# A change to a kernel

A Trainium2 kernel in raw Bass. Each change is traced through the code before it is run; then its result is given, and at the end why.

## The inputs

From the reference program:

~~~python
D_MODEL = 1024
BATCH = 1
SEQ = 256
DEPTH = 2
GRID_W = 64
CTX_LEN = 256
HEAD_DIM = 64
ROPE_PAIRS_PER_AXIS = HEAD_DIM // 4
ROPE_THETA = 10000.0
EPS = 1e-6
Q_BLOCK = 128
NA_HEADS = 8
WIN_ROWS = 8
WIN_COLS = 16
GQA_HEADS = 8
GQA_KV_HEADS = 2
NA_W = NA_HEADS * HEAD_DIM
GQA_Q_W = GQA_HEADS * HEAD_DIM
GQA_KV_W = GQA_KV_HEADS * HEAD_DIM
AB_SPLITS = [NA_W, 2 * NA_W, 3 * NA_W, 3 * NA_W + GQA_Q_W, 3 * NA_W + GQA_Q_W + GQA_KV_W]
AB_IN = 3 * NA_W + GQA_Q_W + 2 * GQA_KV_W
AB_OUT = NA_W + GQA_Q_W
DIFF_HEADS = D_MODEL // (2 * HEAD_DIM)
DIFF_W = DIFF_HEADS * 2 * HEAD_DIM
DIFF_IN = 3 * DIFF_W
N_EXPERTS = 64
TOP_K = 8
D_EXPERT = D_MODEL // 4
ROUTED_SCALE = 2.5
MOE_BLOCK = 128
N_EVEN = (DEPTH + 1) // 2
N_ODD = DEPTH // 2
kernel_name = 'hybrid_na_gqa_diffattn_moe_dit'
_drawn_inputs = setup_inputs
def setup_inputs(seed: int = 0) -> dict:
    key = jax.random.key(seed)
    keys = jax.random.split(key, 29)
    D, E, F = D_MODEL, N_EXPERTS, D_EXPERT
    def normal(i, shape, scale):
        return jax.random.normal(keys[i], shape, jnp.float32) * scale
    def gain(i, shape):
        return 1.0 + normal(i, shape, 0.05)
    return {
        'x': normal(0, (BATCH, SEQ, D), 1.0),
        'c': normal(1, (BATCH, D), 1.0),
        'ctx': normal(2, (BATCH, CTX_LEN, D), 1.0),
        'c_ctx': normal(3, (D,), 1.0),
        'ada_w': normal(4, (DEPTH, D, 6 * D), 0.5 * D ** -0.5),
        'ada_b': normal(5, (DEPTH, 6 * D), 0.02),
        'norm_mix': gain(6, (DEPTH, D)),
        'norm_ffn': gain(7, (DEPTH, D)),
        'ab_w_in': normal(8, (N_EVEN, D, AB_IN), D ** -0.5),
        'ab_w_out': normal(9, (N_EVEN, AB_OUT, D), AB_OUT ** -0.5),
        'na_rpb': normal(10, (N_EVEN, NA_HEADS, 2 * WIN_ROWS - 1, 2 * WIN_COLS - 1), 0.05),
        'gqa_q_gain': gain(11, (N_EVEN, HEAD_DIM)),
        'gqa_k_gain': gain(12, (N_EVEN, HEAD_DIM)),
        'diff_w_in': normal(13, (N_ODD, D, DIFF_IN), D ** -0.5),
        'diff_w_out': normal(14, (N_ODD, DIFF_W, D), DIFF_W ** -0.5),
        'diff_lq1': normal(15, (N_ODD, HEAD_DIM), 0.1),
        'diff_lk1': normal(16, (N_ODD, HEAD_DIM), 0.1),
        'diff_lq2': normal(17, (N_ODD, HEAD_DIM), 0.1),
        'diff_lk2': normal(18, (N_ODD, HEAD_DIM), 0.1),
        'diff_sub_gain': gain(19, (N_ODD, 2 * HEAD_DIM)),
        'router_w': normal(20, (DEPTH, D, E), D ** -0.5),
        'router_bias': normal(21, (DEPTH, E), 0.01),
        'expert_w_gate': normal(22, (DEPTH, E, D, F), D ** -0.5),
        'expert_w_up': normal(23, (DEPTH, E, D, F), D ** -0.5),
        'expert_w_down': normal(24, (DEPTH, E, F, D), F ** -0.5),
        'shared_w_gate': normal(25, (DEPTH, D, F), D ** -0.5),
        'shared_w_up': normal(26, (DEPTH, D, F), D ** -0.5),
        'shared_w_down': normal(27, (DEPTH, F, D), F ** -0.5),
        'final_norm': gain(28, (D,)),
    }
def setup_inputs(seed=0):
    import zlib
    import numpy as np
    out = dict(_drawn_inputs(seed))
    spreads = {}
    factors = {'na_rpb': 8.0,
     'gqa_q_gain': 5.254,
     'gqa_k_gain': 6.732,
     'diff_lk1': 2.781,
     'diff_lk2': 3.674,
     'diff_sub_gain': 3.006}
    for name, (base, spread) in spreads.items():
        noise = np.random.default_rng([zlib.crc32(name.encode()), seed]).standard_normal(out[name].shape)
        drawn = base * np.exp(spread * noise) if base else spread * noise
        out[name] = jnp.asarray(drawn.astype(out[name].dtype))
    for name, factor in factors.items():
        out[name] = (out[name] * factor).astype(out[name].dtype)
    return out
~~~

## The kernel

This version passes the check below. Parts that the changes do not touch are left out, as marked.

~~~python
from contextlib import ExitStack
import numpy as np
import concourse.bass as bass
from concourse import mybir
F32 = mybir.dt.float32
BF16 = mybir.dt.bfloat16
I32 = mybir.dt.int32
ALU = mybir.AluOpType
ACT = mybir.ActivationFunctionType
AX = mybir.AxisListType.X
P = 128
D = 1024
KD = D // P
CTX = 256
LAT = 256
GRID_W = 64
WIN_COLS = 16
WIN_ROWS = 8
HEAD = 64
# ... lines 20 to 23 left out
DIFF_HEADS = 8
EPS = 1e-6
SCALE = HEAD ** -0.5
E = 64
# ... lines 28 to 31 left out
LAM_INIT = 0.8 - 0.6 * float(np.exp(-0.3))
STREAMS = 2
TILES = (CTX + LAT) // P
# ... lines 35 to 38 left out
REL = NA_ROWS + 2
ROPE = HEAD // 2
# ... lines 41 to 54 left out
UNITS = SLOTS // UNIT
BATCH = 4
# ... lines 57 to 61 left out
        assert sorted(set(rank for rank, _ in units)) == list(range(E)) and len(units) == sum(caps)
# ... lines 63 to 67 left out
        for u, (rank, _) in enumerate(self.units):
# ... lines 69 to 73 left out
        self.at = {rank: q for q, rank in enumerate(self.seq)}
# ... lines 75 to 80 left out
        for rank, _ in self.units[n * UNITS:(n + 1) * UNITS]:
# ... lines 82 to 100 left out
        places, at = {}, 0
# ... lines 102 to 145 left out
    for half in range(2):
# ... lines 147 to 174 left out
class Stage:
    def __init__(self, core, name):
        self.core, self.nc, self.name, self.sems = core, core.nc, name, []
        self.stack, self.sem_stack = ExitStack(), ExitStack()
        self.left_sems, self.left_stack = core.left
        self.cleared = not self.left_sems
    def __enter__(self):
        return self
    def sb(self, name, shape, dt=F32):
        return self.stack.enter_context(self.nc.sbuf_tensor(f"{self.name}_{name}", shape, dt))
    def sem(self, name):
        s = self.sem_stack.enter_context(self.nc.semaphore(f"{self.name}_{name}"))
        self.sems.append(s)
        return s
    def pool_sem(self, name):
        return self.nc.alloc_semaphore(f"{self.name}_{name}")
    def clear_left(self, sp):
        for s in self.left_sems:
            sp.sem_clear(s)
        self.cleared = True
    def __exit__(self, *a):
        if a[0] is None:
            assert self.cleared
            self.left_stack.close()
            self.core.left = self.sems, self.sem_stack
        self.stack.close()
class Chain:
    def __init__(self, eng, sem):
        self.eng, self.sem, self.n = eng, sem, 0
    def __call__(self, ins):
        self.n += 1
        ins.then_inc(self.sem, 1)
        self.eng.wait_ge(self.sem, self.n)
BLOCK = 512
# ... lines 209 to 216 left out
        for name, src in (("ada_first", ada[0][:, :, 0:2 * D]), ("ab_w_in", a["ab_w_in"][:, :, AB_FIRST * BLOCK:].rearrange("o (k p) n -> p (o k) n", p=P)),
                          ("ab_w_in_rest", a["ab_w_in"][:, :, 0:AB_FIRST * BLOCK].rearrange("o (k p) n -> p (o k) n", p=P)),
                          ("ada_rest", ada[0][:, :, 2 * D:]), ("ada1", ada[1]), ("ab_w_out", a["ab_w_out"].rearrange("o (k p) n -> p (o k) n", p=P)),
                          ("diff_w_kv", a["diff_w_in"][:, :, D:].rearrange("o (k p) n -> p (o k) n", p=P)),
                          ("diff_w_q", a["diff_w_in"][:, :, 0:D].rearrange("o (k p) n -> p (o k) n", p=P)),
                          ("diff_w_out", a["diff_w_out"].rearrange("o (k p) n -> p (o k) n", p=P))):
# ... lines 223 to 227 left out
    def feed(self, sp, upto, first, used=None):
# ... lines 229 to 236 left out
    def take(self, pe, n):
        pe.wait_ge(self.loaded[n % STREAM], 16 * (n // STREAM + 1))
        return self.at(n)
class Core:
    def __init__(self, nc, ctx, a):
        def sb(name, shape, dt=F32):
            return ctx.enter_context(nc.sbuf_tensor(name, shape, dt))
# ... lines 244 to 250 left out
        self.hT = sb("hT", [P, KD, TILES * P])
# ... lines 252 to 255 left out
        self.ps = ctx.enter_context(nc.psum_tensor("ps", [P, 8, 512], F32))
        self.xn = self.piece(0, 2)
    def c(self, name):
        return self.const[:, CONST[name][0]:CONST[name][1]]
# ... lines 260 to 267 left out
    def __init__(self, core, st, jobs, first, sum_banks, col_banks):
        self.core, self.jobs, self.first = core, jobs, first
        self.sum_banks, self.col_banks = sum_banks, col_banks
        self.part = st.sb("part", [P, 2, BLOCK])
        self.sums_ready, self.part_ready = st.sem("sums_ready"), st.sem("part_ready")
        self.colsum_ready, self.col_done = st.sem("colsum_ready"), st.sem("col_done")
# ... lines 274 to 276 left out
        core, nc = self.core, self.core.nc
# ... lines 278 to 280 left out
        bank = self.sum_banks[n % len(self.sum_banks)]
# ... lines 282 to 287 left out
        core, nc = self.core, self.core.nc
# ... lines 289 to 291 left out
        bank = self.col_banks[n % len(self.col_banks)]
# ... lines 293 to 300 left out
        bank = self.sum_banks[n % len(self.sum_banks)]
        self.core.nc.vector.tensor_copy(self.part[:, n % 2, :], self.core.ps[:, bank, :]).then_inc(self.part_ready, 1)
    def dve_take(self, dve, n):
        dve.wait_ge(self.colsum_ready, n + 1)
        layer, block = self.jobs[n]
        out = self.core.mod[:, layer].rearrange("p j s -> p (j s)")[:, 8 * block:8 * block + 8]
        self.core.nc.vector.tensor_copy(out, self.core.ps[:, self.col_banks[n % len(self.col_banks)],
                                                          0:8]).then_inc(self.col_done, 1)
    def dve_finish(self, dve, link):
        dve.wait_ge(self.col_done, len(self.jobs))
        for layer in sorted({l for l, _ in self.jobs}):
            self.dve_finish_layer(link, layer)
    def dve_finish_layer(self, link, layer):
        core, nc = self.core, self.core.nc
# ... lines 315 to 320 left out
        for which in range(2):
# ... lines 322 to 332 left out
        self.core, self.jobs, self.first, self.bank = core, jobs, first, bank
        part = st.sb("part", [P, 2, BLOCK])
        self.part = [part[:, 0, :], part[:, 1, :]] + [rows[:, i * BLOCK:(i + 1) * BLOCK] for i in range(2, PARTS)]
# ... lines 336 to 341 left out
        self.rows = {l: rows[:, i * BLOCK:(i + 1) * BLOCK] for i, l in enumerate(self.layers)}
    def pe_sums(self, pe, n):
        core, nc = self.core, self.core.nc
# ... lines 345 to 361 left out
        layer, _ = self.jobs[n]
        at = 8 * self.of[layer].index(n)
# ... lines 364 to 368 left out
        core, nc = self.core, self.core.nc
# ... lines 370 to 380 left out
        at, blocks = self.layers.index(layer), len(self.of[layer])
# ... lines 382 to 384 left out
        turned = self.core.ps[:, self.bank, 0:8 * blocks].rearrange("p (j n s) -> p j n s", j=4, s=STREAMS)
# ... lines 386 to 391 left out
    def __init__(self, core, st, tiles):
        self.core, self.tiles = core, tiles
        self.ss, self.rs = st.sb("ss", [P, TILES]), st.sb("rs", [P, 3, TILES])
        self.sq_ready, self.var_ready, self.root_ready = st.sem("sq"), st.sem("var"), st.sem("root")
        self.row_ready, self.inverse = st.sem("row"), st.sem("inverse")
# ... lines 397 to 399 left out
    def act_root(self, act, i):
        act.wait_ge(self.var_ready, i + 1)
        self.core.nc.scalar.activation(self.rs[:, 1, i:i + 1], self.rs[:, 0, i:i + 1],
                                       ACT.Sqrt).then_inc(self.root_ready, 1)
    def dve_rows(self, dve, i):
        nc, rs = self.core.nc, self.rs
# ... lines 406 to 418 left out
        rows = st.sb("rows", [P, P])
# ... lines 420 to 424 left out
        e_ready, silu_ready, rowsT, own = (st.sem(n) for n in ("e_ready", "silu_ready", "rowsT", "own"))
# ... lines 426 to 443 left out
            def _(act):
                act.wait_ge(cond_in, 32)
                nc.scalar.activation(tmp[:, 0, :], cond[:].rearrange("p s k -> p (s k)"), ACT.Exp,
                                     scale=-1.0).then_inc(e_ready, 1)
                for i in range(TILES):
                    act.wait_ge(x_in[i // 2], 16)
                    norm.act_square(act, i)
                    norm.act_root(act, i)
# ... lines 452 to 462 left out
                nc.tensor.transpose(core.ps[:, 6, 0:P], rows[:], core.c("ident")).then_inc(rowsT, 1)
# ... lines 464 to 483 left out
def norm_transpose(core, layer, which, streams, sync=None):
# ... lines 485 to 488 left out
        turned, taken = st.sem("turned"), [st.sem("taken_dve"), st.sem("taken_act")]
        items = [(i, s, k) for i, s in enumerate(streams) for k in range(KD)]
# ... lines 491 to 496 left out
            def _(sp):
                if sync:
                    sync(sp)
                st.clear_left(sp)
            @block.scalar
            def _(act):
                for n in range(1, len(items), 2):
                    act.wait_ge(turned, n + 1)
                    out, src, amp, shift = scaled(n)
                    nc.scalar.activation(out, src, ACT.Identity, scale=amp, bias=shift).then_inc(taken[1], 1)
            @block.tensor
            def _(pe):
                for n, (i, s, k) in enumerate(items):
                    if n >= 8:
                        pe.wait_ge(taken[n % 2], (n - 8) // 2 + 1)
                    for j in range(2):
                        mm = nc.tensor.transpose(core.ps[:, n % 8, j * P:(j + 1) * P],
                                                 xn[:, 2 * i + j, k * P:(k + 1) * P], core.c("ident"))
                    mm.then_inc(turned, 1)
            @block.vector
            def _(dve):
                for n in range(0, len(items), 2):
                    dve.wait_ge(turned, n + 1)
                    out, src, amp, shift = scaled(n)
                    nc.vector.tensor_scalar(out, src, amp, shift, ALU.mult, ALU.add).then_inc(taken[0], 1)
def rotate(nc, link, pairs, tmp, cos, sin):
    heads = pairs.shape[1]
# ... lines 524 to 533 left out
class QKNorm:
    ITEMS = [("q", c) for c in range(4)] + [("k", g) for g in range(GQA_KV)]
    def __init__(self, core, st, a, w):
        self.core, self.a, self.w = core, a, w
        self.gain = st.sb("gain", [P, 2, HEAD])
        self.sq = st.sb("sq", [P, TILES, GQA_HEADS * HEAD])
# ... lines 540 to 543 left out
        self.gains_in, self.own = st.sem("gains_in"), st.sem("own")
        self.var_ready, self.root_ready = st.sem("var_ready"), st.sem("root_ready")
        self.qk_ready, self.turned = st.sem("qk_ready"), st.sem("turned")
        self.taken = [st.sem("taken_dve"), st.sem("taken_act")]
# ... lines 548 to 550 left out
    def act_root(self, act):
        nc = self.core.nc
        act.wait_ge(self.var_ready, 1)
        nc.scalar.activation(self.ss[:, 2, :], self.ss[:, 1, :], ACT.Sqrt)
        nc.scalar.activation(self.sk[:, 2, :], self.sk[:, 1, :], ACT.Sqrt).then_inc(self.root_ready, 1)
    def place(self, n):
        kind, c = self.ITEMS[n]
        return (self.w.qbT if kind == "q" else self.w.kbT)[:, c, :], self.core.ps[:, n, :]
    def act_take(self, act):
        for n in range(1, len(self.ITEMS), 2):
            act.wait_ge(self.turned, n + 1)
            self.core.nc.scalar.copy(*self.place(n)).then_inc(self.taken[1], 1)
    def dve_take(self, dve):
        for n in range(0, len(self.ITEMS), 2):
            dve.wait_ge(self.turned, n + 1)
            self.core.nc.vector.tensor_copy(*self.place(n)).then_inc(self.taken[0], 1)
    def dve_norm(self, dve):
        core, nc = self.core, self.core.nc
        gain, sq, ss, sk, tmp, kdup = self.gain, self.sq, self.ss, self.sk, self.tmp, self.kdup
        q, k = self.w.qb, self.w.kvb[:, :, 0:GQA_KV * HEAD]
        link = Chain(dve, self.own)
# ... lines 572 to 602 left out
    def pe_turn(self, pe):
        nc = self.core.nc
        pe.wait_ge(self.qk_ready, 1)
        for n, (kind, c) in enumerate(self.ITEMS):
            for t in range(TILES):
                src = self.w.qb[:, t, c * P:(c + 1) * P] if kind == "q" else \
                    self.kdup[:, t, c].rearrange("p u d -> p (u d)")
                mm = nc.tensor.transpose(self.core.ps[:, n, t * P:(t + 1) * P], src, self.core.c("ident"))
            mm.then_inc(self.turned, 1)
# ... lines 612 to 614 left out
    rows = 2 * WIN_ROWS - 1
# ... lines 616 to 619 left out
        summed, taken = st.sem("summed"), st.sem("taken")
        blocks = [3, 4, 0, 1, 2]
        items = [(b, j) for b in blocks for j in range(4)]
        qk = QKNorm(core, st, a, w)
        def target(b, j):
            if b < 2:
                return (w.qaT, w.kaT)[b][:, j, :]
            return w.kvb[:, j, :] if b == 4 else (w.va, w.qb)[b - 2][:, j, :]
        with nc.Block() as block:
            @block.sync
            def _(sp):
                qk.load(sp)
                core.stream.feed(sp, core.stream.end["ab_w_in_rest"] + STREAM, first, lambda b: (summed, 4 * b + 4))
                st.clear_left(sp)
# ... lines 634 to 668 left out
            def _(dve):
                dve.wait_ge(taken, 8)
                qk.dve_norm(dve)
                qk.dve_take(dve)
            @block.scalar
            def _(act):
                for n, (b, j) in enumerate(items):
                    if n == 8:
                        qk.act_root(act)
                    act.wait_ge(summed, n + 1)
                    nc.scalar.activation(target(b, j), core.ps[:, n % 8, 0:widths[b]], ACT.Copy,
                                         scale=SCALE if b == 0 else 1.0).then_inc(taken, 1)
                qk.act_take(act)
def attend_even(core, w):
    nc = core.nc
    with Stage(core, "attn0") as st:
# ... lines 685 to 688 left out
        scored, max_ready, exp_ready, recip_ready = (
            st.sem(n) for n in ("scored", "max_ready", "exp_ready", "recip_ready"))
        norm_pool, norm_act = st.sem("norm_pool"), st.sem("norm_act")
        turned, pT_ready, summed, out_done = st.sem("turned"), st.sem("pT_ready"), st.sem("summed"), st.sem("out_done")
        own, rest_own = st.sem("own"), st.sem("rest_own")
        items = [(2 * c + e, s, i) for c in range(HEADS // 2) for s in range(STREAMS) for i in range(2) for e in range(2)]
# ... lines 695 to 719 left out
        with nc.Block() as block:
            @block.sync
            def _(sp):
                core.stream.feed(sp, core.stream.end["ab_w_out"], rest.first, rest.used)
                st.clear_left(sp)
# ... lines 725 to 780 left out
            def _(dve):
                def take_max(n):
# ... lines 783 to 785 left out
                    bank = 2 * (n // 2 % 2) + n % 2
# ... lines 787 to 818 left out
            def _(act):
# ... lines 820 to 824 left out
                def exp(n):
                    nk = keys(items[n][1])
                    bank = 2 * (n // 2 % 2) + n % 2
# ... lines 828 to 830 left out
                def scale(n):
# ... lines 832 to 835 left out
                    nc.scalar.activation(pn[:, n % 4, 0:nk], p[:, n % 4, 0:nk], ACT.Copy,
                                         scale=mx[:, n % 4, 3:4]).then_inc(norm_act, 1)
# ... lines 838 to 851 left out
            def _(pool):
                for n in (n for n in range(len(items)) if n % 3 != 2):
                    nk = keys(items[n][1])
                    pool.wait_ge(recip_ready, n + 1)
                    if n >= 4:
# ... lines 857 to 863 stand in the diff
    with Stage(core, f"out{layer}") as st:
        diag = st.sb("diag", [P, len(streams), KD, P])
        grow = st.sb("grow", [P, len(streams), D])
# ... lines 867 to 869 left out
        score = core.pool[:, 1, D:D + NT * E]
        diag_ready, spread, gates_ready = st.sem("diag_ready"), st.sem("spread"), st.sem("gates_ready")
        summed, added, own = st.sem("summed"), st.sem("added"), st.sem("own")
        ffn_diag, ffn_spread, ffn_taken = st.sem("ffn_diag"), st.sem("ffn_spread"), st.sem("ffn_taken")
        turned, h_dve, h_act = st.sem("turned"), st.sem("h_dve"), st.sem("h_act")
        paired, pair_taken, logits = st.sem("paired"), st.sem("pair_taken"), st.sem("logits")
# ... lines 876 to 881 stand in the diff
            t = tiles[i]
            return (core.hT[:, k, t * P:(t + 1) * P],
                    core.ps[:, turn_bank(i) + k // 4, (k % 4) * P:(k % 4 + 1) * P],
                    core.amp[:, layer, 1, t // 2, k:k + 1], core.shift_column(layer, 1, t // 2, k))
        with nc.Block() as block:
            @block.sync
            def _(sp):
                sw.load(sp)
                st.clear_left(sp)
            @block.tensor
            def _(pe):
# ... lines 893 to 925 left out
                def pair_of(i):
                    t = tiles[i]
                    if i == 0:
                        pe.wait_ge(sw.rw_in, 16)
# ... lines 930 to 939 left out
                def fold(i):
                    if i == 0:
                        pe.wait_ge(sw.table_in, 16)
                    pe.wait_ge(pair_taken, i + 1)
# ... lines 944 to 949 stand in the diff
                    for k in range(KD):
                        mm = nc.tensor.matmul(core.ps[:, n % 2, :], core.hT[:, k, oT_at(t)], wo[:, k, :],
# ... lines 952 to 976 left out
            def _(dve):
                def take_h(i):
                    dve.wait_ge(turned, 2 * i + 1)
                    for k in range(4):
                        out, src, amp, shift = h_part(i, k)
                        ins = nc.vector.tensor_scalar(out, src, amp, shift, ALU.mult, ALU.add)
                    ins.then_inc(h_dve, 1)
                def take_pair(i):
                    dve.wait_ge(paired, i + 1)
                    if i >= 2:
# ... lines 987 to 997 stand in the diff
                                          core.ps[:, 6:8, :]).then_inc(gates_ready, 1)
                for n, (t, half) in enumerate(items):
                    if n == 1:
                        for i, s in enumerate(streams):
                            for k in range(KD):
                                ins = nc.vector.tensor_scalar(diag[:, i, k, :], core.c("ident"),
# ... lines 1004 to 1008 left out
                    nc.vector.tensor_tensor(prod[:, n % 2, :], core.ps[:, n % 2, :],
                                            grow[:, streams.index(t // 2), cols], ALU.mult).then_inc(own, 1)
                    dve.wait_ge(own, n + 1)
# ... lines 1012 to 1027 left out
            def _(act):
                def take_h(i):
                    act.wait_ge(turned, 2 * i + 2)
                    for k in range(4, KD):
                        out, src, amp, shift = h_part(i, k)
                        ins = nc.scalar.activation(out, src, ACT.Identity, scale=amp, bias=shift)
                    ins.then_inc(h_act, 1)
                def take_ffn(i):
# ... lines 1036 to 1041 stand in the diff
                    norm.act_root(act, i)
                    if i >= 1:
# ... lines 1044 to 1051 left out
class EvenBuffers:
    def __init__(self, core, stack):
        nc = core.nc
        def sb(name, shape):
            return stack.enter_context(nc.sbuf_tensor(name, shape, F32))
# ... lines 1057 to 1060 left out
        self.rpb_rows = nc.dram_tensor("rpb_rows", (NA_HEADS * (2 * WIN_ROWS - 1), P), F32, kind="Internal").ap()
# ... lines 1062 to 1067 left out
class SharedWeights:
    def __init__(self, core, stack, a, layer):
        nc = core.nc
        def sb(name, shape):
            return stack.enter_context(nc.sbuf_tensor(f"{name}{layer}", shape, F32))
        self.a, self.layer = a, layer
# ... lines 1074 to 1081 left out
        a, layer = self.a, self.layer
# ... lines 1083 to 1088 left out
class Routing:
    def __init__(self, core, stack, a, layer, tiles, out):
# ... lines 1091 to 1095 left out
        self.ffn_gate = stack.enter_context(nc.sbuf_tensor(f"ffn_gate{layer}", [P, len(self.streams), D], F32))
# ... lines 1097 to 1116 left out
def feed_forward(core, r, sw, final_norm):
    nc = core.nc
    plan, layer, tiles = r.plan, r.layer, r.tiles
    U, R, W = plan.U, plan.R, plan.W
# ... lines 1121 to 1910 left out
def combine_project(core, r, w):
    nc = core.nc
    COLS = BLOCK
# ... lines 1914 to 1916 left out
    with Stage(core, "mix1") as st:
# ... lines 1918 to 1934 left out
        with nc.Block() as block:
# ... lines 1936 to 1981 left out
            def _(dve):
                link = Chain(dve, own)
                for t in range(TILES):
# ... lines 1985 to 2005 left out
                    nc.vector.tensor_scalar(rs[:, 0, t:t + 1], ss[:, t:t + 1], 1.0 / D, EPS, ALU.mult,
                                            ALU.add).then_inc(var_ready, 1)
                    dve.wait_ge(root_ready, t + 1)
# ... lines 2009 to 2011 left out
                    dve.wait_ge(turned, 2 * t + 1)
                    for k in range(4):
                        out, src, amp, shift = h_part(t, k)
# ... lines 2015 to 2017 left out
                def turn_pairs(x, t):
                    cos = core.c("cos")[:, (t - 2) * ROPE:(t - 1) * ROPE]
                    sin = core.c("sin")[:, (t - 2) * ROPE:(t - 1) * ROPE]
                    rotate(nc, link, x.rearrange("p (h r two) -> p h r two", r=ROPE, two=2), tmp, cos, sin)
                for t in (2, 3):
                    dve.wait_ge(kv_taken, kv * t + 2)
                    turn_pairs(w.k[:, t, :], t)
                for n in range(kv * TILES, len(items)):
                    t, b = items[n]
# ... lines 2027 to 2035 stand in the diff
                    act.wait_ge(x_ready, t + 1)
                    nc.scalar.activation(xn[:, t, :], core.x[:, t, :], ACT.Square,
                                         accum_out=ss[:, t:t + 1]).then_inc(sq_ready, 1)
                    act.wait_ge(var_ready, t + 1)
                    nc.scalar.activation(rs[:, 1, t:t + 1], rs[:, 0, t:t + 1], ACT.Sqrt).then_inc(root_ready, 1)
                def take_h(t):
                    act.wait_ge(turned, 2 * t + 2)
                    for k in range(4, KD):
                        out, src, amp, shift = h_part(t, k)
# ... lines 2045 to 2049 left out
                for t in range(TILES):
                    for b in range(kv):
                        if t + 1 < TILES and b == 1:
                            square(t + 1)
                        if t + 1 < TILES and b == kv - 1:
                            take_h(t + 1)
                        n = kv * t + b
# ... lines 2057 to 2115 stand in the diff
        p = st.sb("p", [P, 4, 2, KEYS])
        pd = st.sb("pd", [P, 2, KEYS])
        pT = st.sb("pT", [P, 2, 4, P])
        mx = st.sb("mx", [P, 4, 2, 2])
        sm = st.sb("sm", [P, 4, 4])
# ... lines 2121 to 2135 stand in the diff
                def score(n):
# ... lines 2137 to 2142 stand in the diff
                                              w.kT[base:base + HEAD, h, :], start=True, stop=True)
                    mm.then_inc(scored, 1)
                def turn(n):
# ... lines 2146 to 2151 left out
                    mm.then_inc(turned, 1)
                def weigh(n):
# ... lines 2154 to 2156 left out
                        pe.wait_ge(o_taken, n - 1)
                    for kt in range(4):
# ... lines 2159 to 2169 stand in the diff
            def _(act):
                def exps(n):
# ... lines 2172 to 2177 left out
                    ins.then_inc(exp_ready, 1)
                def take_turned(n):
                    act.wait_ge(turned, n + 1)
                    if n >= 2:
                        act.wait_ge(summed, n - 1)
                    nc.scalar.copy(pT[:, n % 2].rearrange("p k q -> p (k q)"), core.ps[:, 2 + n % 2, :]).then_inc(pT_ready, 1)
                def square_out(n):
                    act.wait_ge(o_taken, n + 1)
                    if n >= 2:
                        act.wait_ge(o_squared, n - 1)
                    h, t = items[n]
# ... lines 2189 to 2203 stand in the diff
                                            ALU.mult, ALU.mult).then_inc(scaled, 1)
            @block.vector
            def _(dve):
                def take_max(n):
                    dve.wait_ge(scored, n + 1)
                    if n >= 4:
                        dve.wait_ge(exp_ready, n - 3)
                    nc.vector.tensor_reduce(mx[:, n % 4, 0, :], core.ps[:, sc(n):sc(n) + 2, :], AX, ALU.max).then_inc(max_own, 1)
                    dve.wait_ge(max_own, n + 1)
                    nc.vector.tensor_scalar(mx[:, n % 4, 1, :], mx[:, n % 4, 0, :], -1.0, None, ALU.mult).then_inc(max_ready, 1)
                def recip(n):
                    dve.wait_ge(exp_ready, n + 1)
                    nc.vector.reciprocal(sm[:, n % 4, 2:4], sm[:, n % 4, 0:2]).then_inc(recip_ready, 1)
                def mix(n):
                    dve.wait_ge(scaled, n + 1)
                    if n >= 2:
                        dve.wait_ge(turned, n - 1)
                    nc.vector.scalar_tensor_tensor(out=pd[:, n % 2, :], in0=p[:, n % 4, 0, :], scalar=sm[:, n % 4, 2:3],
                                                   in1=p[:, n % 4, 1, :], op0=ALU.mult, op1=ALU.add).then_inc(mixed, 1)
                def take_out(n):
# ... lines 2224 to 2229 stand in the diff
                    if 1 <= n < N + 1:
# ... lines 2231 to 2298 stand in the diff
        modulation(core, a)
        w = OddBuffers(core)
        with ExitStack() as stack:
            r = Routing(core, stack, a, 0, list(range(TILES)), None)
            layer_even(core, a)
            with ExitStack() as weights:
                sw = SharedWeights(core, weights, a, 0)
                project_out(core, 0, "ab_w_out", r.tiles, lambda t: slice(t * P, (t + 1) * P), r.ffn_gate, sw)
                feed_forward(core, r, sw, a["final_norm"])
# ... lines 2308 to 2317 stand in the diff
        "diff_sub_gain", "router_w", "router_bias", "expert_w_gate", "expert_w_up", "expert_w_down",
        "shared_w_gate", "shared_w_up", "shared_w_down", "final_norm"]
_OUT = (1, LAT, D)
# ... lines 2321 to 2333 left out
~~~

## The check

Each version is built for the chip and then run in the instruction-level simulator with its race detector on. The run must end, and the outputs must be finite and agree with the reference within bounds. A version can fail by a data race, a semaphore race, a deadlock, NaN or inf, wrong values, a read of memory that it has not written, or a refusal by the build. The simulator fills memory that was never written with NaN and refuses most reads of bytes that still belong to an earlier tile. The race detector takes semaphore waits and drains, with what follows from them, as order. Queue order serves between TensorE's matmuls and transposes, except in the row-tile case below; on another engine it does not order a compute instruction's write after an earlier compute instruction's read, whatever the distance. It also counts as data races, when nothing orders them, two engines on one PSUM bank and 32-partition quadrant, reads included; two matmuls from different row tiles of one tiling mode into one bank and quadrant; and two Pool instructions in which different Q7 cores both read or both write the same 16 partitions, the cores being counted from each operand's start partition. A wait on an engine's compute instruction covers its earlier compute instructions. Most reads of SBUF or PSUM bytes last written under another tensor's name are refused, padding included.

## Change 1, to the kernel above

~~~diff
--- before.py
+++ after.py
@@ -857,7 +857,7 @@
                         pool.wait_ge(turned, n - 3)
                     nc.gpsimd.tensor_scalar(pn[:, n % 4, 0:nk], p[:, n % 4, 0:nk], mx[:, n % 4, 3:4], None,
                                             ALU.mult).then_inc(norm_pool, 1)
-def project_out(core, layer, which_w, tiles, oT_at, ffn_gate, sw):
+def project_out(core, layer, which_w, tiles, oT_at, ffn_gate, sw, heads=None):
     nc = core.nc
     streams = sorted({t // 2 for t in tiles})
     NT = len(tiles)
@@ -876,6 +876,7 @@
         first = core.stream.start[which_w]
         items = [(t, half) for t in tiles for half in range(2)]
         norm = RowNorm(core, st, tiles)
+        late = HeadNorm(core, st, heads, 1, (4, 5)) if heads else None
         turn_bank = lambda i: 4 + 2 * (i % 2)
         ffn_bank = lambda i: 0 if i == len(streams) - 1 else 6
         def h_part(i, k):
@@ -944,6 +945,9 @@
                     nc.tensor.matmul(core.ps[:, 2, 2 * P + i * E:2 * P + (i + 1) * E], pair[:, i % 2, :], sw.t("fold"),
                                      start=True, stop=True).then_inc(logits, 1)
                 for n, (t, half) in enumerate(items):
+                    if late and n == 2:
+                        late.pe_turn(pe)
+                        late.wait_taken(pe)
                     wo = core.stream.take(pe, first + half)
                     if n >= 2:
                         pe.wait_ge(added, n - 1)
@@ -987,11 +991,15 @@
                         dve.wait_ge(logits, i - 1)
                     nc.vector.tensor_copy(pair[:, i % 2, :],
                                           core.ps[:, 2, (i % 2) * P:(i % 2 + 1) * P]).then_inc(pair_taken, 1)
+                if late:
+                    late.dve_var(dve)
                 for i, s in enumerate(streams):
                     for k in range(KD):
                         ins = nc.vector.tensor_scalar(diag[:, i, k, :], core.c("ident"),
                                                       core.gate_column(layer, 0, s, k), None, ALU.mult)
                     ins.then_inc(diag_ready, 1)
+                if late:
+                    late.dve_rows(dve)
                 for i, s in enumerate(streams):
                     dve.wait_ge(spread, i + 1)
                     nc.vector.tensor_copy(grow[:, i, :].rearrange("p (h c) -> p h c", h=2),
@@ -1036,6 +1044,10 @@
                     act.wait_ge(ffn_spread, i + 1)
                     nc.scalar.copy(ffn_gate[:, i, :].rearrange("p (h c) -> p h c", h=2),
                                    core.ps[:, ffn_bank(i):ffn_bank(i) + 2, :]).then_inc(ffn_taken, 1)
+                if late:
+                    late.act_root(act)
+                    late.act_take(act, 0)
+                    late.act_take(act, 1)
                 for i in range(NT):
                     act.wait_ge(added, 2 * i + 2)
                     norm.act_square(act, i)
@@ -2027,9 +2039,9 @@
                     dve.wait_ge(summed, n + 1)
                     nc.vector.tensor_scalar(w.q[:, t - 2, (b - kv) * COLS:(b - kv + 1) * COLS], core.ps[:, n % 6, :],
                                             SCALE, None, ALU.mult).then_inc(q_taken, 1)
-                    if b == kv + 1:
+                    if b == kv + 1 and t == 2:
                         dve.wait_ge(q_taken, n - kv * TILES + 1)
-                        turn_pairs(w.q[:, t - 2, :], t)
+                        turn_pairs(w.q[:, 0, :], t)
             @block.scalar
             def _(act):
                 def square(t):
@@ -2057,59 +2069,55 @@
                         act.wait_ge(summed, n + 1)
                         out = (w.k, w.v)[b // 2][:, t, (b % 2) * COLS:(b % 2 + 1) * COLS]
                         nc.scalar.copy(out, core.ps[:, n % 6, :]).then_inc(kv_taken, 1)
-def turn_odd(core, a, w):
-    nc = core.nc
-    with Stage(core, "turn1") as st:
-        lam = st.sb("lam", [P, 4, HEAD])
-        dots = st.sb("dots", [P, 4])
-        lam_in, own = st.sem("lam_in"), st.sem("own")
-        dots_ready, exps_ready = st.sem("dots_ready"), st.sem("exps_ready")
-        turned, taken = st.sem("turned"), [st.sem("taken_dve"), st.sem("taken_act")]
-        items = [("k", c, 0) for c in range(KD)] + [("k", c, 1) for c in range(KD)] + [("q", c, 1) for c in range(KD)]
-        def target(kind, c, s):
-            return w.kT[:, c, s * CTX:(s + 1) * CTX] if kind == "k" else w.qT[:, c, :]
-        with nc.Block() as block:
-            @block.sync
-            def _(sp):
-                for i, name in enumerate(("diff_lq1", "diff_lk1", "diff_lq2", "diff_lk2")):
-                    sp.dma_start(lam[:, i, :], a[name].to_broadcast([P, HEAD])).then_inc(lam_in, 16)
-                sp.dma_start(w.sub_gain[:], a["diff_sub_gain"].to_broadcast([P, 2 * HEAD])).then_inc(lam_in, 16)
-                st.clear_left(sp)
-            @block.tensor
-            def _(pe):
-                for n, (kind, c, s) in enumerate(items):
-                    if n >= 8:
-                        pe.wait_ge(taken[n % 2], (n - 8) // 2 + 1)
-                    for j in range(2):
-                        src = w.k[:, 2 * s + j] if kind == "k" else w.q[:, j]
-                        mm = nc.tensor.transpose(core.ps[:, n % 8, j * P:(j + 1) * P], src[:, c * P:(c + 1) * P],
-                                                 core.c("ident"))
-                    mm.then_inc(turned, 1)
-            @block.scalar
-            def _(act):
-                for n in range(1, len(items), 2):
-                    act.wait_ge(turned, n + 1)
-                    nc.scalar.copy(target(*items[n]), core.ps[:, n % 8, 0:CTX]).then_inc(taken[1], 1)
-                act.wait_ge(dots_ready, 1)
-                nc.scalar.activation(dots[:, 2:4], dots[:, 0:2], ACT.Exp).then_inc(exps_ready, 1)
-            @block.vector
-            def _(dve):
-                link = Chain(dve, own)
-                def take(n):
-                    dve.wait_ge(turned, n + 1)
-                    nc.vector.tensor_copy(target(*items[n]), core.ps[:, n % 8, 0:CTX]).then_inc(taken[0], 1)
-                for n in range(0, len(items), 2):
-                    take(n)
-                dve.wait_ge(lam_in, 16 * 5)
-                for i in range(2):
-                    link(nc.vector.tensor_tensor(lam[:, 2 * i, :], lam[:, 2 * i, :], lam[:, 2 * i + 1, :], ALU.mult))
-                    ins = nc.vector.tensor_reduce(dots[:, i:i + 1], lam[:, 2 * i, :], AX, ALU.add)
-                ins.then_inc(dots_ready, 1)
-                link(nc.vector.tensor_scalar(w.sub_gain[:], w.sub_gain[:], 1.0 - LAM_INIT, None, ALU.mult))
-                dve.wait_ge(exps_ready, 1)
-                link(nc.vector.tensor_tensor(dots[:, 0:1], dots[:, 3:4], dots[:, 2:3], ALU.subtract))
-                link(nc.vector.tensor_scalar(w.neg_lam[:], dots[:, 0:1], -LAM_INIT, None, ALU.add))
-def attend_odd(core, w):
+class HeadNorm:
+    def __init__(self, core, st, w, t, banks):
+        self.core, self.w, self.t, self.banks = core, w, t, banks
+        self.rs = st.sb(f"head_rs{t}", [P, 3, DIFF_HEADS])
+        self.rows = core.pool[:, 4, t * D:(t + 1) * D]
+        self.var_ready, self.root_ready, self.inverse, self.rows_ready, self.turned = (
+            st.sem(f"head_{n}{t}") for n in ("var", "root", "inverse", "rows", "turned"))
+        self.taken = [st.sem(f"head_taken{t}_{half}") for half in range(2)]
+    def dve_var(self, dve):
+        H = DIFF_HEADS
+        self.core.nc.vector.tensor_scalar(self.rs[:, 0, :], self.w.o_sq[:, self.t * H:(self.t + 1) * H], 1.0 / P, EPS,
+                                          ALU.mult, ALU.add).then_inc(self.var_ready, 1)
+    def act_root(self, act):
+        act.wait_ge(self.var_ready, 1)
+        self.core.nc.scalar.activation(self.rs[:, 1, :], self.rs[:, 0, :], ACT.Sqrt).then_inc(self.root_ready, 1)
+    def dve_rows(self, dve):
+        nc, H = self.core.nc, DIFF_HEADS
+        dve.wait_ge(self.root_ready, 1)
+        nc.vector.reciprocal(self.rs[:, 2, :], self.rs[:, 1, :]).then_inc(self.inverse, 1)
+        dve.wait_ge(self.inverse, 1)
+        for half in range(2):
+            h = slice(half * H // 2, (half + 1) * H // 2)
+            scale = self.rs[:, 2, h].rearrange("p (h o) -> p h o", o=1).to_broadcast([P, H // 2, P])
+            nc.vector.tensor_tensor(self.rows.rearrange("p (h d) -> p h d", d=P)[:, h], self.w.o[:, self.t, h, :], scale,
+                                    ALU.mult).then_inc(self.rows_ready, 1)
+    def pe_turn(self, pe):
+        nc = self.core.nc
+        for half in range(2):
+            pe.wait_ge(self.rows_ready, half + 1)
+            for i in range(4):
+                at = (4 * half + i) * P
+                mm = nc.tensor.transpose(self.core.ps[:, self.banks[half], i * P:(i + 1) * P], self.rows[:, at:at + P],
+                                         self.core.c("ident"))
+            mm.then_inc(self.turned, 1)
+    def place(self, half):
+        return (self.core.hT[:, 4 * half:4 * half + 4, self.t * P:(self.t + 1) * P],
+                self.core.ps[:, self.banks[half], :].rearrange("p (h q) -> p h q", q=P))
+    def dve_take(self, dve, half):
+        dve.wait_ge(self.turned, half + 1)
+        out, src = self.place(half)
+        self.core.nc.vector.tensor_scalar(out, src, self.w.gain[:, 0:1], None, ALU.mult).then_inc(self.taken[half], 1)
+    def act_take(self, act, half):
+        act.wait_ge(self.turned, half + 1)
+        out, src = self.place(half)
+        self.core.nc.scalar.activation(out, src, ACT.Copy, scale=self.w.gain[:, 0:1]).then_inc(self.taken[half], 1)
+    def wait_taken(self, eng):
+        for half in range(2):
+            eng.wait_ge(self.taken[half], 1)
+def attend_odd(core, a, w):
     nc = core.nc
     KEYS = CTX + LAT
     with Stage(core, "attn1") as st:
@@ -2121,15 +2129,34 @@
         sq = st.sb("sq", [P, 2, P])
         o_squared = st.sem("o_squared")
         sc = lambda n: (0, 6)[n % 2]
+        lam = st.sb("lam", [P, 4, HEAD])
+        dots = st.sb("dots", [P, 4])
+        lam_in, own, dots_ready, exps_ready = (st.sem(n) for n in ("lam_in", "own", "dots_ready", "exps_ready"))
+        lam_ready = st.sem("lam_ready")
+        parts_turned, part_taken, rotated, last_q = (
+            st.sem(n) for n in ("parts_turned", "part_taken", "rotated", "last_q"))
+        head_norm = HeadNorm(core, st, w, 0, (0, 1))
+        def part(n):
+            if n < 2 or n >= KD + 2:
+                t, half = (0, n) if n < 2 else (1, n - KD - 2)
+                return [w.q[:, t, (4 * half + i) * P:(4 * half + i + 1) * P] for i in range(4)], \
+                    w.qT[:, 4 * half:4 * half + 4, t * P:(t + 1) * P]
+            return [w.k[:, i, (n - 2) * P:(n - 1) * P] for i in range(4)], w.kT[:, n - 2, :]
+        def part_bank(n):
+            return n if n < 8 else n - 6
+        PARTS_ODD = KD + 4
         names = ("scored", "max_own", "max_ready", "exp_ready", "recip_ready", "scaled", "mixed", "turned",
                  "pT_ready", "summed", "o_taken")
         (scored, max_own, max_ready, exp_ready, recip_ready, scaled, mixed, turned, pT_ready, summed,
          o_taken) = (st.sem(n) for n in names)
-        items = [(h, t) for h in range(DIFF_HEADS) for t in range(2)]
+        items = [(h, t) for t in range(2) for h in range(DIFF_HEADS)]
         N = len(items)
         with nc.Block() as block:
             @block.sync
             def _(sp):
+                for i, name in enumerate(("diff_lq1", "diff_lk1", "diff_lq2", "diff_lk2")):
+                    sp.dma_start(lam[:, i, :], a[name].to_broadcast([P, HEAD])).then_inc(lam_in, 16)
+                sp.dma_start(w.gain[:], a["diff_sub_gain"].rearrange("o p -> p o")).then_inc(lam_in, 16)
                 st.clear_left(sp)
             @block.tensor
             def _(pe):
@@ -2137,6 +2164,12 @@
                     h, t = items[n]
                     if n >= 2:
                         pe.wait_ge(exp_ready, n - 1)
+                    if n == 0:
+                        pe.wait_ge(part_taken, KD)
+                    elif n == 1:
+                        pe.wait_ge(part_taken, KD + 2)
+                    elif n == DIFF_HEADS:
+                        pe.wait_ge(last_q, 2)
                     for c in range(2):
                         base = HEAD * c
                         mm = nc.tensor.matmul(core.ps[:, sc(n) + c, :], w.qT[base:base + HEAD, h, t * P:(t + 1) * P],
@@ -2159,11 +2192,24 @@
                         mm = nc.tensor.matmul(core.ps[:, 4 + n % 2, 0:P], pT[:, n % 2, kt, :],
                                               w.v[:, kt, h * P:(h + 1) * P], start=kt == 0, stop=kt == 3)
                     mm.then_inc(summed, 1)
+                for n in range(PARTS_ODD):
+                    if n >= 8:
+                        pe.wait_ge(part_taken, n - 5)
+                    if n == KD + 2:
+                        pe.wait_ge(rotated, 1)
+                    for i, src in enumerate(part(n)[0]):
+                        mm = nc.tensor.transpose(core.ps[:, part_bank(n), i * P:(i + 1) * P], src, core.c("ident"))
+                    mm.then_inc(parts_turned, 1)
                 for n in range(N + 4):
                     if n < N:
                         score(n)
                     if 3 <= n < N + 3:
+                        if n == 3:
+                            pe.wait_ge(last_q, 2)
                         turn(n - 3)
+                    if n == N + 3:
+                        pe.wait_ge(exp_ready, N)
+                        head_norm.pe_turn(pe)
                     if 4 <= n:
                         weigh(n - 4)
             @block.scalar
@@ -2189,15 +2235,26 @@
                     at = DIFF_HEADS * t + h
                     nc.scalar.activation(sq[:, n % 2, :], w.o[:, t, h, :], ACT.Square,
                                          accum_out=w.o_sq[:, at:at + 1]).then_inc(o_squared, 1)
+                for n in range(KD + 2):
+                    act.wait_ge(parts_turned, n + 1)
+                    out, bank = part(n)[1], core.ps[:, part_bank(n), :]
+                    nc.scalar.copy(out, bank.rearrange("p (h q) -> p h q", q=P) if n < 2 else bank).then_inc(part_taken, 1)
+                act.wait_ge(dots_ready, 1)
+                nc.scalar.activation(dots[:, 2:4], dots[:, 0:2], ACT.Exp).then_inc(exps_ready, 1)
                 for n in range(N + 5):
                     if n < N:
                         exps(n)
                     if 3 <= n < N + 3:
                         take_turned(n - 3)
+                    if n == N:
+                        head_norm.act_root(act)
                     if 5 <= n:
                         square_out(n - 5)
+                    if n == N + 3:
+                        head_norm.act_take(act, 1)
             @block.gpsimd
             def _(pool):
+                pool.wait_ge(lam_ready, 2)
                 for n in range(N):
                     pool.wait_ge(recip_ready, n + 1)
                     nc.gpsimd.tensor_scalar(p[:, n % 4, 1, :], p[:, n % 4, 1, :], sm[:, n % 4, 3:4], w.neg_lam[:, 0:1],
@@ -2224,6 +2281,25 @@
                     h, t = items[n]
                     dve.wait_ge(summed, n + 1)
                     nc.vector.tensor_copy(w.o[:, t, h, :], core.ps[:, 4 + n % 2, 0:P]).then_inc(o_taken, 1)
+                link = Chain(dve, own)
+                dve.wait_ge(lam_in, 16 * 5)
+                for i in range(2):
+                    link(nc.vector.tensor_tensor(lam[:, 2 * i, :], lam[:, 2 * i, :], lam[:, 2 * i + 1, :], ALU.mult))
+                    ins = nc.vector.tensor_reduce(dots[:, i:i + 1], lam[:, 2 * i, :], AX, ALU.add)
+                ins.then_inc(dots_ready, 1)
+                nc.vector.tensor_scalar(w.gain[:], w.gain[:], 1.0 - LAM_INIT, None, ALU.mult).then_inc(lam_ready, 1)
+                dve.wait_ge(lam_ready, 1)
+                rotate(nc, link, w.q[:, 1, :].rearrange("p (h r two) -> p h r two", r=ROPE, two=2),
+                       core.x[:, 0:2, :].rearrange("p i (j c) -> p (i j) c", j=2),
+                       core.c("cos")[:, ROPE:2 * ROPE], core.c("sin")[:, ROPE:2 * ROPE])
+                dve.sem_inc(rotated, 1)
+                for n in range(KD + 2, PARTS_ODD):
+                    dve.wait_ge(parts_turned, n + 1)
+                    nc.vector.tensor_copy(part(n)[1], core.ps[:, part_bank(n), :].rearrange("p (h q) -> p h q", q=P)
+                                          ).then_inc(last_q, 1)
+                dve.wait_ge(exps_ready, 1)
+                link(nc.vector.tensor_tensor(dots[:, 0:1], dots[:, 3:4], dots[:, 2:3], ALU.subtract))
+                nc.vector.tensor_scalar(w.neg_lam[:], dots[:, 0:1], -LAM_INIT, None, ALU.add).then_inc(lam_ready, 1)
                 for n in range(N + 5):
                     if n < N:
                         take_max(n)
@@ -2231,68 +2307,33 @@
                         recip(n - 1)
                     if 2 <= n < N + 2:
                         mix(n - 2)
+                    if n == DIFF_HEADS + 5:
+                        dve.wait_ge(o_squared, DIFF_HEADS)
+                        head_norm.dve_var(dve)
+                    if n == N + 2:
+                        head_norm.dve_rows(dve)
                     if 5 <= n:
                         take_out(n - 5)
-def norm_heads(core, w):
-    nc = core.nc
-    H = DIFF_HEADS
-    with Stage(core, "subnorm") as st:
-        sq = st.sb("sq", [P, 2 * H, 2 * HEAD])
-        rs = st.sb("rs", [P, 4, 2 * H])
-        own, var_ready, root_ready, o_ready, turned, taken = (
-            st.sem(n) for n in ("own", "var_ready", "root_ready", "o_ready", "turned", "taken"))
-        o = w.o[:].rearrange("p t h d -> p (t h) d")
-        with nc.Block() as block:
-            @block.sync
-            def _(sp):
-                st.clear_left(sp)
-            @block.vector
-            def _(dve):
-                link = Chain(dve, own)
-                nc.vector.tensor_scalar(rs[:, 1, :], w.o_sq[:], 1.0 / P, EPS, ALU.mult, ALU.add).then_inc(var_ready, 1)
-                dve.wait_ge(root_ready, 1)
-                link(nc.vector.reciprocal(rs[:, 3, :], rs[:, 2, :]))
-                for t in range(2):
-                    for h in range(H):
-                        n = t * H + h
-                        ins = nc.vector.scalar_tensor_tensor(out=sq[:, n, :], in0=o[:, n, :], scalar=rs[:, 3, n:n + 1],
-                                                             in1=w.sub_gain[:], op0=ALU.mult, op1=ALU.mult)
-                    ins.then_inc(o_ready, 1)
-                for n in range(4):
-                    dve.wait_ge(turned, n + 1)
-                    t, half = n // 2, n % 2
-                    nc.vector.tensor_copy(core.hT[:, 4 * half:4 * half + 4, t * P:(t + 1) * P],
-                                          core.ps[:, n, :].rearrange("p (h q) -> p h q", q=P)).then_inc(taken, 1)
-            @block.scalar
-            def _(act):
-                act.wait_ge(var_ready, 1)
-                nc.scalar.activation(rs[:, 2, :], rs[:, 1, :], ACT.Sqrt).then_inc(root_ready, 1)
-            @block.tensor
-            def _(pe):
-                for n in range(4):
-                    pe.wait_ge(o_ready, n // 2 + 1)
-                    for i in range(4):
-                        mm = nc.tensor.transpose(core.ps[:, n, i * P:(i + 1) * P], sq[:, 4 * n + i, :], core.c("ident"))
-                    mm.then_inc(turned, 1)
+                    if n == N + 3:
+                        head_norm.dve_take(dve, 0)
 class OddBuffers:
     def __init__(self, core):
         self.nc = core.nc
         self.k, self.v = core.piece(0, 2), core.piece(2, 2)
         self.q = core.pool[:, 4, :].rearrange("p (t d) -> p t d", t=2)
-    def more(self, stack):
+    def more(self, core, stack):
+        self.o = core.x[:, 0:2, :].rearrange("p t (h d) -> p t h d", d=2 * HEAD)
+        self.o_sq = stack.enter_context(self.nc.sbuf_tensor("o_sq", [P, 2 * DIFF_HEADS], F32))
+        self.gain = stack.enter_context(self.nc.sbuf_tensor("head_gain", [P, 1], F32))
+        self.neg_lam = stack.enter_context(self.nc.sbuf_tensor("neg_lam", [P, 1], F32))
+    def turned(self, stack):
         def sb(name, shape):
             return stack.enter_context(self.nc.sbuf_tensor(name, shape, F32))
         self.qT, self.kT = sb("qT1", [P, KD, LAT]), sb("kT1", [P, KD, CTX + LAT])
-        self.o = sb("o1", [P, 2, DIFF_HEADS, 2 * HEAD])
-        self.o_sq = sb("o_sq", [P, 2 * DIFF_HEADS])
-        self.sub_gain = sb("sub_gain", [P, 2 * HEAD])
-        self.neg_lam = sb("neg_lam", [P, 1])
 def layer_odd(core, a, w):
     with ExitStack() as stack:
-        w.more(stack)
-        turn_odd(core, a, w)
-        attend_odd(core, w)
-        norm_heads(core, w)
+        w.turned(stack)
+        attend_odd(core, a, w)
 def backbone(nc, a, out):
     with ExitStack() as ctx:
         core = Core(nc, ctx, a)
@@ -2308,10 +2349,11 @@
             combine_project(core, r, w)
         with ExitStack() as stack:
             r = Routing(core, stack, a, 1, [2, 3], out)
+            w.more(core, stack)
             layer_odd(core, a, w)
             with ExitStack() as weights:
                 sw = SharedWeights(core, weights, a, 1)
-                project_out(core, 1, "diff_w_out", r.tiles, lambda t: slice((t - 2) * P, (t - 1) * P), r.ffn_gate, sw)
+                project_out(core, 1, "diff_w_out", r.tiles, lambda t: slice((t - 2) * P, (t - 1) * P), r.ffn_gate, sw, w)
                 feed_forward(core, r, sw, a["final_norm"])
 _INS = ["x", "c", "ctx", "c_ctx", "ada_w", "ada_b", "norm_mix", "norm_ffn", "ab_w_in", "ab_w_out", "na_rpb",
         "gqa_q_gain", "gqa_k_gain", "diff_w_in", "diff_w_out", "diff_lq1", "diff_lk1", "diff_lq2", "diff_lk2",
~~~

### Trace

1. The hunks, in order.
   - `project_out` gains `heads` and builds `late = HeadNorm(core, st, heads, 1, (4, 5))`. PE gets a turn and wait at `n == 2`, DVE gets var and rows, and ACT gets root and two takes.
   - `combine_project` now rotates, of `w.q`, only `w.q[:, 0, :]`.
   - `turn_odd` is removed and class `HeadNorm` is added (`rs`, rows in `core.pool[:, 4]`, five semaphores plus two `taken`).
   - `attend_odd` takes over the lambda work, twelve transposed parts, the rotation of `w.q[:, 1]`, a t-major `items`, and a HeadNorm for tile 0 on banks 0 and 1.
   - `norm_heads` is removed. `w.o` moves to `core.x[:, 0:2]`. `o_sq`, `gain` and `neg_lam` move to the outer stack.

2. Transposed parts, with KD=8 and PARTS_ODD=12. Parts 0,1 are q tile 0, parts 2..9 are k chunks 0..7, and parts 10,11 are q tile 1. `part_bank` gives 0..7, then 2,3,4,5. Is a bank overwritten before it is taken? Part 8 waits `part_taken` 3, which covers part 2 on bank 2. Part 9 waits 4 (part 3, bank 3), part 10 waits 5 (part 4) and part 11 waits 6 (part 5). Each count covers exactly the old owner.

3. Handover to the scores. `score(0)` writes banks 0,1 after `part_taken` 8, so parts 0..7 are out; it needs qT head 0 (part 0) and kT 0 (part 2). `score(1)` writes 6,7 after count 10, so all kT chunks are written before heads 1..7. `score(8)` is the first with t=1 and waits `last_q` 2. `turn(0)` uses bank 2, whose part 8 was taken by count 10. `weigh(0)` uses bank 4 after the `last_q` 2 wait at n=3. The row-tile matmuls into a bank are separated from the full transposes by these semaphores.

4. Start-up cycle? ACT copies parts 0..9 needing only PE. PE then waits `rotated`, for which DVE needs only the DMAs: `16 * 5` matches four lambda loads plus `w.gain`. DVE raises `dots_ready`, rotates, takes parts 10,11 and then waits `exps_ready`. ACT gives that after its ten copies. No link points backwards.

5. Is `dve.sem_inc(rotated, 1)` too early? The Trainium skill's PSUM page says a sequencer increment is no completion signal for engine work. Here `rotate` receives `link`, and `Chain` does `eng.wait_ge(self.sem, self.n)` after each instruction. With the last instruction linked, that wait precedes the increment. The body at 524 to 533 is left out, so nothing printed contradicts it.

6. Rotation scratch is `core.x[:, 0:2, :]` as [P, 4, 512]; 16 heads × 32 pairs = 512. The cos slice ROPE:2*ROPE is the old formula at t=3. Context tiles 0,1 of `core.x` have no further printed use as x, since the routing is `[2, 3]`. Later `take_out` writes the same bytes as `w.o`. Are the scratch reads over? The linked `dots[:, 0:1]` instruction waits on `own` after the rotation and covers earlier DVE work. The tensor stays `core.x`.

7. Lambda and gain. `lam_ready` becomes 1 at the gain and 2 at `neg_lam`; Pool waits 2 before reading `w.neg_lam`. The value is exp(dot2) − exp(dot1) − LAM_INIT, as before. After a transpose, partition p is dimension p of the head, so `gain` [P,1] replaces the broadcast row correctly. Its DRAM view [128,1] fills all 128 partitions. `ACT.Copy` with a pointer scale is already used by `scale(n)` in the even layer. `tensor_scalar` on DVE takes one PSUM input.

8. Tile 0 norm, N=16. At DVE n=13, `o_squared` 8 is awaited. ACT does `square_out(7)` at its n=12, needing `o_taken` 8, which DVE gave at its n=12. ACT's n=12 also needs `turned` 10, fed by `mix(9)` at DVE n=11. That closes. `o_sq` columns 0..7 are items 0..7 under the t-major order. ACT takes the root at n=16, and DVE builds rows at n=18 after `root_ready` and `inverse`.

9. Rows overwrite `w.q[:, 0]`. PE read it in parts 0,1, and DVE had waited `parts_turned` 12, which covers those. The `w.o` reads are ordered through `o_squared`. The scale is a [P,4,1] view broadcast to [P,4,128], with halves 0:4 and 4:8.

10. Tail. PE at n=19 waits `exp_ready` 16, so banks 0,1 (`score(14)`) are free, then turns. `weigh(15)` needs `o_taken` 14, given by `take_out(13)` at DVE n=18 after the rows. DVE at n=19 does `take_out(14)` (`weigh(14)` was PE n=18), then takes bank 0. ACT does `square_out(14)`, then takes bank 1. At n=20 DVE does `take_out(15)`. No cycle; the two readers sit on different banks.

11. `project_out`, layer 1: items (2,0), (2,1), (3,0), (3,1). The first two read `hT` columns 0:128, filled in attn1. At n=2 PE needs `rows_ready`. DVE issued that before the items, after ACT's root. ACT's takes are placed before its norm loop, and PE's n=0,1 wait on no `added`. Could an h transpose on PE wait for ACT's norm before n=2? Those lines (952 to 976) are left out, but tile 2's norm needs `added` 2.

12. Banks 4,5 there: `grow` comes from 6:8, ffn from 0:2, pair and logits from bank 2, and projections from 0,1. `turn_bank(0)` is 4, but PE has passed `wait_taken` by the time of later turns. `h_part` writes `hT` columns 256 and up; `late` writes 128:256. `wait_taken` checks both halves before the third projection.

13. Does another user hold `pool[:, 4, D:]` in project_out? `xn` is `piece(0, 2)` and `score` is in `pool[:, 1]`. The stream already coexists with `w.q`. Lines 867 to 869 are left out. `w.o[:, 1]`, `o_sq[8:16]` and `gain` were written in attn1, and they live in `core` or the outer stack.

14. Omitted t=3 rotation in mix1: `w.q[:, 1]` is written there and first read in attn1 after the Block ends. It is rotated exactly once. Space: `o1` (8 KiB) goes, about 1 KiB comes in attn1, and under 300 bytes come in out1.

15. Forecast: no fault emerges. The riskiest new access is the reuse of banks 0,1 and of `w.q[:, 0]` by `head_norm`, closed by `pe.wait_ge(exp_ready, N)` and by DVE's `parts_turned` waits. What remains open lies in left-out lines of `rotate` and `project_out`.

Verdict before the run: it passes the check (chance of passing: 82 in 100).

### Result

The version passed the check. It also gave the right result on a Trainium2 chip.

## Why change 1 passed

A near version failed with a data race:

~~~text
RaceCondition: Single-core race (core 0)
WRITE(out1_diag) without proper synchronization with prior op READ(o_sq) which is DVE instruction #1003, but this WRITE is only synchronized with DVE instructions through #1002.
Prior Instruction I-11248 : DVE TensorScalarPtr out=[dt.float32@out1_head_rs1_set:[[24, 128], [1, 8]]] in=[dt.float32@o_sq_set+8:[[16, 128], [1, 8]], 0.0078125, 0.000001] op0=AluOpType.mult reverse0=False op1=AluOpType.add reverse1=False apply_transpose=False is_tensor_scalar_addr=False is_scalar_tensor_tensor=False is_tensor_tensor_scan=False negate_second_output=False  update:S[out1_head_var1]++1
[cut]
~~~

From that version to this one:

~~~diff
--- before.py
+++ after.py
@@ -2322,15 +2322,16 @@
         self.k, self.v = core.piece(0, 2), core.piece(2, 2)
         self.q = core.pool[:, 4, :].rearrange("p (t d) -> p t d", t=2)
-    def more(self, stack):
+    def more(self, core, stack):
+        self.o = core.x[:, 0:2, :].rearrange("p t (h d) -> p t h d", d=2 * HEAD)
+        self.o_sq = stack.enter_context(self.nc.sbuf_tensor("o_sq", [P, 2 * DIFF_HEADS], F32))
+        self.gain = stack.enter_context(self.nc.sbuf_tensor("head_gain", [P, 1], F32))
+        self.neg_lam = stack.enter_context(self.nc.sbuf_tensor("neg_lam", [P, 1], F32))
+    def turned(self, stack):
         def sb(name, shape):
             return stack.enter_context(self.nc.sbuf_tensor(name, shape, F32))
         self.qT, self.kT = sb("qT1", [P, KD, LAT]), sb("kT1", [P, KD, CTX + LAT])
-        self.o = sb("o1", [P, 2, DIFF_HEADS, 2 * HEAD])
-        self.o_sq = sb("o_sq", [P, 2 * DIFF_HEADS])
-        self.gain = sb("gain", [P, 1])
-        self.neg_lam = sb("neg_lam", [P, 1])
 def layer_odd(core, a, w):
     with ExitStack() as stack:
-        w.more(stack)
+        w.turned(stack)
         attend_odd(core, a, w)
 def backbone(nc, a, out):
@@ -2349,4 +2350,5 @@
         with ExitStack() as stack:
             r = Routing(core, stack, a, 1, [2, 3], out)
+            w.more(core, stack)
             layer_odd(core, a, w)
             with ExitStack() as weights:
~~~

The easiest place to break was the lifetime of what `HeadNorm` reads in `project_out`. `late.dve_var(dve)` reads `w.o_sq`, `dve_rows` reads `w.o[:, 1]`, and the takes read `w.gain`, all after `layer_odd` has returned.

In the near version `w.more(stack)` ran inside `layer_odd`. Its `with ExitStack()` therefore released `o1`, `o_sq` and `gain` before the stage `out1` allocated. `diag`, the first `st.sb` there, received bytes of `o_sq`. The message pairs the read `o_sq_set+8` (eight columns, tile 1, result in `out1_head_rs1_set`, update `out1_head_var1`) with WRITE(`out1_diag`). The `diag` `tensor_scalar` loop follows `late.dve_var(dve)` on DVE with no wait, so the write is synchronized only through #1002 while the read is #1003.

Two rules decide: a released tensor's bytes may go to the next one (code and message), and DVE queue order does not order a write after an earlier read (the check's description, shown by the message).

In this version `w.more(core, stack)` runs on the stack of `backbone` that also spans `project_out`, and `self.o` is a view of `core.x[:, 0:2, :]`. The same two instructions still follow each other without a wait, but touch different bytes. Only `qT1` and `kT1` are released early, and `project_out` does not read them in the printed lines.

The trace in hindsight. Step 13 decided it: `w.o[:, 1]`, `o_sq[8:16]` and `gain` "live in `core` or the outer stack". That is the protection the near version lacked, although step 15 ranked banks 0,1 and `w.q[:, 0]` as riskier. Recounted and correct: part waits 3 to 6, `o_squared` 8 at n=13, rows at n=18, the turn at n=19.

Step 5 rested on the left-out body of `rotate`, steps 11 and 12 on left-out parts of `project_out`, and step 13 partly on a guess that the stream coexists with `w.q`. Step 11 did not follow ACT's ffn copies, which wait on `ffn_spread`. They are the body of `take_ffn(i)`, which is only defined before `late.act_root(act)`. Its calls and the producer of `ffn_spread` are left out. The pass settles these for the simulator, and the reported right result supports them on the chip.

To carry over. When a change moves a read into a later stage, check that every buffer it reads was allocated on a stack that outlives that stage. Check too whether the stage's first writes on the same engine could fall on released bytes with no wait between.
